# A change to a kernel

A Trainium2 kernel in raw Bass for eight cores. Each change is traced through the code before it is run; then its result is given, and at the end why.

## The inputs

From the reference program:

~~~python
D_MODEL = 1024
BATCH = 8
SEQ = 2048
DEPTH = 4
GRID_W = 64
CTX_LEN = 256
N_MIXERS = 3
Q_BLOCK = 128
ROPE_THETA = 10000.0
EPS = 1e-6
N_MOD = 6
FFN_HIDDEN = -(-(8 * D_MODEL) // (3 * 256)) * 256
CONV_WIDTH = 3
GQA_HEAD_DIM = 128
GQA_HEADS = D_MODEL // GQA_HEAD_DIM
GQA_KV_HEADS = max(GQA_HEADS // 4, 1)
GQA_GROUP = GQA_HEADS // GQA_KV_HEADS
GQA_SCALE = GQA_HEAD_DIM ** -0.5
MLA_HEADS = D_MODEL // 128
MLA_NOPE = 128
MLA_ROPE = 64
MLA_V = 128
MLA_KV_RANK = D_MODEL // 4
MLA_Q_RANK = 3 * MLA_KV_RANK
MLA_SCALE = (MLA_NOPE + MLA_ROPE) ** -0.5
N_A = (DEPTH + 2) // 3
N_B = (DEPTH + 1) // 3
N_C = DEPTH // 3
def setup_inputs(seed: int = 0) -> dict:
    key = jax.random.key(seed)
    ks = iter(jax.random.split(key, 40))
    D = D_MODEL
    f32 = jnp.float32
    def w(shape, fan_in, mult=1.0):
        return jax.random.normal(next(ks), shape, f32) * (mult * fan_in ** -0.5)
    def gain(shape):
        return 1.0 + 0.02 * jax.random.normal(next(ks), shape, f32)
    return {
        'x': jax.random.normal(next(ks), (BATCH, SEQ, D), f32),
        'c': jax.random.normal(next(ks), (BATCH, D), f32),
        'ctx': jax.random.normal(next(ks), (BATCH, CTX_LEN, D), f32),
        'c_ctx': jax.random.normal(next(ks), (D,), f32),
        'ada_w': w((DEPTH, D, N_MOD * D), D, 0.5),
        'ada_b': 0.02 * jax.random.normal(next(ks), (DEPTH, N_MOD * D), f32),
        'norm1_g': gain((DEPTH, D)),
        'norm2_g': gain((DEPTH, D)),
        'ffn_w1': w((DEPTH, D, FFN_HIDDEN), D),
        'ffn_w3': w((DEPTH, D, FFN_HIDDEN), D),
        'ffn_w2': w((DEPTH, FFN_HIDDEN, D), FFN_HIDDEN),
        'conv_w_in': w((N_A, D, 3 * D), D),
        'conv_w': w((N_A, CONV_WIDTH, D), CONV_WIDTH),
        'conv_w_out': w((N_A, D, D), D),
        'gqa_wq': w((N_B, D, GQA_HEADS * GQA_HEAD_DIM), D),
        'gqa_wk': w((N_B, D, GQA_KV_HEADS * GQA_HEAD_DIM), D),
        'gqa_wv': w((N_B, D, GQA_KV_HEADS * GQA_HEAD_DIM), D),
        'gqa_q_norm': gain((N_B, GQA_HEAD_DIM)),
        'gqa_k_norm': gain((N_B, GQA_HEAD_DIM)),
        'gqa_wo': w((N_B, GQA_HEADS * GQA_HEAD_DIM, D), GQA_HEADS * GQA_HEAD_DIM),
        'mla_w_dq': w((N_C, D, MLA_Q_RANK), D),
        'mla_q_norm': gain((N_C, MLA_Q_RANK)),
        'mla_w_uq': w((N_C, MLA_Q_RANK, MLA_HEADS * (MLA_NOPE + MLA_ROPE)), MLA_Q_RANK),
        'mla_w_dkv': w((N_C, D, MLA_KV_RANK + MLA_ROPE), D),
        'mla_kv_norm': gain((N_C, MLA_KV_RANK)),
        'mla_w_ukv': w((N_C, MLA_KV_RANK, MLA_HEADS * (MLA_NOPE + MLA_V)), MLA_KV_RANK),
        'mla_wo': w((N_C, MLA_HEADS * MLA_V, D), MLA_HEADS * MLA_V),
        'final_g': gain((D,)),
    }
~~~

## The kernel

This version passes the check below. Parts that the changes do not touch are left out, as marked.

~~~python
import contextlib
import numpy as np
import ml_dtypes
import concourse.bass as bass
import concourse.mybir as mybir
from concourse.bass_utils import run_bass_kernel_spmd
F32 = mybir.dt.float32
BF16 = mybir.dt.bfloat16
AF = mybir.ActivationFunctionType
ALU = mybir.AluOpType
D = 1024
NT = 2304
NCTX = 256
SEQ = 2048
# ... lines 15 to 17 left out
TCH = [(0, 256), (256, 512), (768, 512), (1280, 512), (1792, 512)]
# ... lines 19 to 21 left out
NW = 6
VP = 130
FGROUPS = [list(range(0, 8)), list(range(8, 15)), list(range(15, 22))]
# ... lines 25 to 30 stand in the diff
def h_base(l, s):
    return 8 if (l, s) >= (2, 1) else 0
def u_at(l, c, n):
# ... lines 34 to 51 left out
    def up(self, event):
        n = self.n
        self.n += 1
        self.where[event] = (n // self.SPAN, n % self.SPAN + 1)
        return (self.sems[n // self.SPAN] if self.sems else None, 1)
    def at(self, event):
        if not self.sems:
            return (None, 0)
        i, v = self.where[event]
        return (self.sems[i], v)
class Waiter:
# ... lines 63 to 65 left out
    def wait_ge(self, sem, value):
        if value > 0 and self.met.get(id(sem), 0) < value:
            self.e.wait_ge(sem, value)
            self.met[id(sem)] = value
class Slots:
# ... lines 71 to 74 left out
    def take(self, left_by, among=None):
        among = tuple(among) if among is not None else tuple(range(self.n))
# ... lines 77 to 79 left out
        before = self.left[i]
        self.left[i] = left_by
        return i, before
class Quiet:
    def wait_ge(self, *a, **k):
        return self
# ... lines 86 to 92 stand in the diff
        self.loads = []
        self.bank = Slots(8)
        self.tf = Slots(3)
        self.tb = Slots(4)
        self.ob = Slots(2)
        self.pp = Slots(3)
# ... lines 99 to 107 stand in the diff
        self.squared = set()
        self.sq_by = {}
# ... lines 110 to 112 left out
        self.mod_done = {l: 0 for l in range(DEPTH)}
        self.build()
    def piece(self, kind, **k):
# ... lines 116 to 126 stand in the diff
    def ps(self, left_by, among=None):
        return self.bank.take(left_by, among if among is not None else self.MAIN)
    def ps2(self, left_by, firsts):
        b, bf = self.bank.take(left_by, firsts)
# ... lines 131 to 133 left out
    def spawn(self, line, gen, delay=0):
        self.side[line].append([gen, self.clock + delay])
        return gen
    def step(self, line, early=True):
        q = self.side[line]
        while q:
            if not early and q[0][1] > self.clock:
                return False
            try:
                q[0][1] = self.clock + (next(q[0][0]) or 0)
                return True
            except StopIteration:
                q.pop(0)
        return False
    def pump(self, k=1, lines=("next", "val", "out", "mod"), early=True):
        for got in range(k):
            for i in range(len(lines)):
                self.turn += 1
                if self.step(lines[self.turn % len(lines)], early):
                    break
            else:
                return got
        return k
    def complete(self, line, gen=None):
# ... lines 158 to 175 stand in the diff
        self.piece("sq", l=l, s=s, n=n, c=c, eng=eng)
        self.sq_by[(l, s, n, c)] = (eng, "sq", l, s, n, c)
# ... lines 178 to 183 stand in the diff
                    yield
            yield
        ss = self.ps(("dve", "hm") + key + (7,), self.FILL)
        self.piece("nss", l=l, s=s, n=n, ss=ss, sq=[self.sq_by[key + (c,)] for c in range(8)])
        yield
        self.need_mod(l, 3 * s + 1)
        self.piece("nr", l=l, s=s, n=n, ss=ss)
        for c in range(0, 8, 2):
            it = self.piece("nap", l=l, s=s, n=n, c=c, ss=ss)
            it["tm"] = [self.tf.take(("act", "h") + key + (c + q,)) for q in range(2)]
# ... lines 194 to 199 stand in the diff
                self.norm_begun.add((l, s, n))
                self.spawn("out", self.gen_norm(l, s, n))
    def need_norm(self, l, s, n):
        while (l, s, n) not in self.norm_done:
            self.step("out")
# ... lines 205 to 212 left out
    def ffn(self, l, chunks, then):
        early, late = self.split(l, 1, chunks)
        if l + 1 < DEPTH:
            self.spawn("mod", self.gen_mod(l + 1))
        else:
            self.piece("diag")
        for gi, grp in enumerate(FGROUPS):
# ... lines 220 to 230 left out
            first = 2 if gi == 0 and early and late else 0
# ... lines 232 to 245 left out
            for pi, pchunks in enumerate(passes):
                for d in range(8):
                    wt = self.load_w(("ffn_w2", l, grp[0] * 128, d * 128), len(grp) * 128, 128)
                    for n in pchunks:
# ... lines 250 to 257 left out
                        if pi == 1:
                            self.pump(1 if l + 1 < DEPTH else 2, ("out",))
                    if pi == 0:
                        self.pump(1)
                while pending:
                    self.square(*pending.pop(0))
                if pi == 0 and gi == 2:
                    if l + 1 < DEPTH:
                        self.spawn_norms(l + 1, 0, [n for n in pchunks if n in then])
                    else:
                        for n in pchunks:
                            self.spawn("out", self.gen_final(n))
    def conv(self, l, chunks):
        j = l // 3
        early, late = self.split(l, 0, chunks)
        self.need_mod(l, 1)
        self.piece("cpad", l=l)
# ... lines 275 to 281 stand in the diff
            it["px"] = self.ps(("act", "xs") + key)
# ... lines 283 to 288 stand in the diff
            it["pb"] = self.ps(("dve", "z") + key)
            it["a0"] = self.tf.take(("dve", "a1") + key)
# ... lines 291 to 297 stand in the diff
                u(c, 0, ws)
                z(c, 0, ws)
# ... lines 300 to 308 left out
        first = 0
        if l == 3:
            first = 2
# ... lines 312 to 342 left out
    def attn(self, l, chunks, heads, rate):
# ... lines 344 to 351 left out
        for i in range(len(stream) + KV_LAG):
# ... lines 353 to 366 left out
            if i >= KV_LAG:
# ... lines 368 to 370 left out
                self.piece("pv", l=l, h=h, n=n, p=p, pp=done[i - KV_LAG], v=heads[h]["v"], obf=obf,
                           first=p == 0, last=p == pairs - 1)
# ... lines 373 to 386 left out
        it = self.piece("otr", l=l, h=h, n=n, o=oslot, plane=plane)
# ... lines 388 to 411 left out
    def gen_pnr(self, l, who, wt, gcol, plane, order=(1, 2, 3, 4, 0)):
# ... lines 413 to 434 left out
        for i in range(len(order) + 1):
# ... lines 436 to 442 left out
            yield 1
    def rope_piece(self, l, who, n, rows, src, plane, ready, rm):
        key = (l, who, n)
        it = self.piece("rope", l=l, who=who, n=n, rows=rows, src=src, plane=plane, ready=ready, rm=rm)
        it["b"] = self.ps(("dve", "rb") + key, self.side_banks)
        it["ta"] = self.tf.take(("dve", "rope") + key)
        it["tb"] = self.tf.take(("dve", "rope") + key)
    def gen_gv(self, l, g, wt, groups):
        for j0, nj in groups:
            for j in (j0, j0 + nj - 1):
                self.need_norm(l, 0, chunk_of(j * 128))
            it = self.piece("gv", l=l, g=g, j0=j0, nj=nj, w=wt)
            it["b"] = self.ps(("act", "gv", l, g, j0), self.side_banks)
            wt["last"] = ("pe", "gv", l, g, j0)
            yield
# ... lines 458 to 463 stand in the diff
        def make(h):
            def gen():
                wq = self.load_w(("gqa_wq", 0, 0, h * 128), D, 128)
                yield from self.gen_pnr(l, ("q", h), wq, VOFF["gqn"], QP[h % 4])
# ... lines 468 to 470 left out
        wk0, wv0, wq0, wk1, wv1 = [self.load_w(x, D, 128) for x in (
            ("gqa_wk", 0, 0, 0), ("gqa_wv", 0, 0, 0), ("gqa_wq", 0, 0, 0), ("gqa_wk", 0, 0, 128), ("gqa_wv", 0, 0, 128))]
        for order, groups in (((1, 2, 0), GVG[:3]), ((3, 4), GVG[3:])):
            for line, who, wt, g, plane in (("next", ("k", 0), wk0, "gkn", 8), ("alt", ("q", 0), wq0, "gqn", QP[0]),
                                            ("next", ("k", 1), wk1, "gkn", 9)):
                self.spawn(line, self.gen_pnr(l, who, wt, VOFF[g], plane, order))
            for g, wt in ((0, wv0), (1, wv1)):
                self.spawn("val", self.gen_gv(l, g, wt, groups))
            while self.side["next"] or self.side["alt"] or self.side["val"]:
                self.pump(1, ("next", "out", "alt", "val"))
        self.attn(l, chunks, heads, 1.0)
    def gen_mla_head(self, l, h, chunks, kv, q):
        par = h % 2
        if q:
            wt = self.load_w(("mla_w_uq", 0, 0, h * 192), 768, 128)
            for n in chunks:
                while h >= 3 and ((h - 3) // 2, n) not in self.projected:
                    self.step("out")
                it = self.piece("mk", l=l, h=h, n=n, w=wt, src=tuple(range(8, 14)), plane=self.mla_q(h), what="Q",
                                ready=("dve", "lat", l, 0, 5, n))
# ... lines 491 to 510 left out
        if kv:
            wt = self.load_w(("mla_w_ukv", 0, 0, h * 256), 256, 256)
            for n in ALL5:
                it = self.piece("mk", l=l, h=h, n=n, w=wt, src=(14, 15), plane=par, what="K",
                                ready=("dve", "lat", l, 1, 1, n))
# ... lines 516 to 525 left out
    def mla(self, l, chunks):
# ... lines 527 to 530 left out
        for which, (wname, cols, base, gcol, parts) in enumerate((
                ("mla_w_dq", 6, 8, VOFF["mqn"], ([n for n in early if n], late)), ("mla_w_dkv", 2, 14, VOFF["mkvn"], (ALL5,)))):
# ... lines 533 to 556 left out
        wt = self.load_w(("mla_w_dkv", 0, 0, 256), D, 64)
# ... lines 558 to 573 left out
        self.spawn("next", heads[0]["make"]())
        self.complete("next")
        self.attn(l, chunks, heads, 1.34)
    def gen_final(self, n):
        ss = self.ps(("act", "rstd", n), self.FILL)
        self.piece("fss", n=n, ss=ss)
        yield
        for t in range(4):
            for half in range(2):
                it = self.piece("fx", n=n, t=t, half=half)
                eng = "act" if half == 0 else "dve"
                it["b"] = self.ps((eng, "fo", n, half, t), self.FILL if n < 3 else None)
                it["o"] = self.fo.take(("out", n, half, t))
                yield
    def build(self):
        for j in range(3):
# ... lines 590 to 601 stand in the diff
            if kind == 0:
                self.conv(l, chunks)
            elif kind == 1:
# ... lines 605 to 608 left out
        for n in (3, 4):
            self.spawn("out", self.gen_final(n))
        self.complete("out")
def _rope_tables():
    rows = np.repeat(np.arange(SEQ // 64, dtype=np.float32), 64)
    cols = np.tile(np.arange(64, dtype=np.float32), SEQ // 64)
# ... lines 615 to 630 left out
def _consts():
    ident = np.eye(128, dtype=np.float32)
# ... lines 633 to 646 left out
class Program:
    def __init__(self):
# ... lines 649 to 658 left out
        self.wd = {
# ... lines 660 to 671 left out
            "mla_w_dkv": inp("mla_w_dkv", [1, D, 320]),
            "mla_w_ukv": inp("mla_w_ukv", [1, 256, 2048]),
            "mla_wo": inp("mla_wo", [1, D, D]),
        }
        self.out = nc.dram_tensor("out", [SEQ, D], F32, kind="ExternalOutput").ap()
# ... lines 677 to 679 left out
    def up(self, *event):
        return self.tally[event[0]].up(event)
    def at(self, event):
        if event is None:
            return (None, 0)
        return self.tally[event[0]].at(event)
    def pl(self, i, n):
        t0, sz = TCH[n]
# ... lines 688 to 694 stand in the diff
    def vt(self, i):
        return self.VT[:, i:i + 1]
    def sp_program(self, e):
        w = Waiter(e)
        e.dma_start(out=self.ident[:], in_=self.ident_d).then_inc(self.s_const, 16)
        e.dma_start(out=self.CB[:], in_=self.cb_d).then_inc(self.s_const, 16)
        for it in self.plan.order:
            k = it["kind"]
            if k == "vec":
                j = it["j"]
                e.dma_start(out=self.VST[:, j, :], in_=self.vecs[j * 128:(j + 1) * 128, :]).then_inc(self.s_vec[j], 16)
            elif k == "xin":
                j = it["j"]
# ... lines 708 to 716 stand in the diff
                    w.wait_ge(*self.at(("dve", "rc", 1, ("q", 7), 4)))
                for u in range(2):
# ... lines 719 to 727 left out
        for slot in sorted(self.out_n):
            w.wait_ge(self.s_out[slot], self.out_n[slot])
    def at_out(self, event):
        if event is not None and event[0] == "out":
# ... lines 732 to 736 left out
    def pool_program(self, e):
        w = Waiter(e)
        for ld in self.plan.loads:
            name, i, r0, c0 = ld["src"]
# ... lines 741 to 746 stand in the diff
        ones = self.CB[:, 0, :]
        w.wait_ge(self.s_const, 32)
        def weights(ld):
            w.wait_ge(self.s_w[ld["slot"]], ld["val"])
            return self.wv(ld)
        for it in self.plan.order:
            k = it["kind"]
            if k == "vec":
# ... lines 755 to 758 left out
                e.transpose(self.PS[b][:, 0:128], self.VST[:, j, :], self.ident[:]).then_inc(*self.up("pe", "vec", j))
            elif k == "xin":
                j = it["j"]
                w.wait_ge(self.s_x[j % 4], 16 * (j // 4 + 1))
                for half in range(2):
                    b, bf = it["b%d" % half]
# ... lines 765 to 780 stand in the diff
                b, bf = it["ss"]
                w.wait_ge(*self.at(bf))
                for c in range(8):
                    w.wait_ge(*self.at(it["sq"][c]))
                    m = e.matmul(self.PS[b][:, 0:sz], ones, self.pl(h_base(l, s) + c, n), start=c == 0, stop=c == 7)
                m.then_inc(*self.up("pe", "ss", l, s, n))
            elif k == "fss":
# ... lines 788 to 793 left out
                for t in range(4):
                    for c in range(8):
                        m = e.matmul(self.PS[b][:, t:t + 1], self.PL[:, 8 + c, t0 + t * 128:t0 + (t + 1) * 128], self.CB[:, 0, 0:1],
                                     start=t == 0 and c == 0, stop=t == 3 and c == 7, skip_group_check=True)
# ... lines 798 to 851 left out
            elif k == "proj":
# ... lines 853 to 855 left out
                w.wait_ge(*self.at(it["ready"]))
                w.wait_ge(*self.at(bf))
                np_ = len(it["planes"])
                for q, plane in enumerate(it["planes"]):
                    ld, row, col = it["ws"][q]
# ... lines 861 to 873 left out
            elif k == "pnr2":
# ... lines 875 to 879 left out
                e.matmul(self.PS[b][:, 0:sz], ones, self.TB[it["sq"][0]][:, 0:sz], start=True, stop=True).then_inc(*self.up("pe", "qss", l, who, n))
# ... lines 881 to 885 left out
            elif k == "rope":
                l, who, n, rows = it["l"], it["who"], it["n"], it["rows"]
                sz = TCH[n][1]
                b, bf = it["b"]
                w.wait_ge(*self.at(it["ready"]))
# ... lines 891 to 905 left out
            elif k == "s":
# ... lines 907 to 911 left out
                else:
                    w.wait_ge(*self.at(("act", "mk", l, h, "Q", n)))
                    w.wait_ge(*self.at(("dve", "rope", l, ("pe", h), n)))
# ... lines 915 to 918 left out
                for t in range(2):
# ... lines 920 to 923 left out
                    else:
                        w.wait_ge(*self.at(("act", "mk", l, h, "K", tn)))
                        w.wait_ge(*self.at(("dve", "rope", l, "kpe", tn) if tn else ("act", "mpe", l, "kpe", 0)))
# ... lines 927 to 930 left out
            elif k == "pv":
                l, h, n, p = it["l"], it["h"], it["n"], it["p"]
                sz = TCH[n][1]
                w.wait_ge(*self.at(("dve", "ones")))
# ... lines 935 to 957 left out
            elif k == "mk":
# ... lines 959 to 962 left out
                w.wait_ge(*self.at(it["ready"]))
# ... lines 964 to 1000 left out
            elif k == "latss":
# ... lines 1002 to 1004 left out
                if it["first"]:
                    w.wait_ge(*self.at(af))
                w.wait_ge(*self.at(("act", "latq", l, which, c, n)))
                e.matmul(self.PS[a][:, 0:sz], ones, self.TB[it["sq"]][:, 0:sz], start=it["first"], stop=it["last"]).then_inc(*self.up("pe", "latss", l, which, c, n))
    def act_program(self, e):
        w = Waiter(e)
        for it in self.plan.order:
            k = it["kind"]
            if k == "cond":
                w.wait_ge(*self.at(("dve", "vec", 0)))
                e.activation(self.condT[:, :, 0], self.VT[:, 0:8], AF.Silu).then_inc(*self.up("act", "cond0"))
                e.activation(self.condT[:, :, 1], self.VT[:, 8:16], AF.Silu).then_inc(*self.up("act", "cond"))
            elif k == "xin":
                j = it["j"]
                b = it["b1"][0]
# ... lines 1020 to 1031 stand in the diff
                    for ev in self.x_ready(l, s, n, c):
                        w.wait_ge(*self.at(ev))
                    t0, sz = TCH[n]
                    e.activation(self.pl(h_base(l, s) + c, n), self.XT[:, c, t0:t0 + sz], AF.Square).then_inc(*self.up("act", "sq", l, s, n, c))
            elif k == "nr":
# ... lines 1037 to 1041 left out
                e.activation(b, b, AF.Ln, scale=1.0 / D, bias=self.epsT[:, 0:1]).then_inc(*self.up("act", "ln", l, s, n))
                w.wait_ge(*self.at(("act", "ln", l, s, n)))
                e.activation(b, b, AF.Exp, scale=-0.5).then_inc(*self.up("act", "r", l, s, n))
            elif k == "nap":
# ... lines 1046 to 1052 stand in the diff
                    w.wait_ge(*self.at(("dve", "hm", l, s, n, c)))
                    e.activation(self.pl(h_base(l, s) + c, n), self.TF[it["tm"][q][0]][:, 0:sz], AF.Identity,
                                 scale=self.MOD[:, l, (3 * s + 1) * 8 + c, j:j + 1], bias=self.MOD[:, l, 3 * s * 8 + c, j:j + 1]).then_inc(*self.up("act", "h", l, s, n, c))
            elif k == "fss":
# ... lines 1057 to 1059 left out
                e.activation(b, b, AF.Ln, scale=1.0 / D, bias=self.epsT[:, 0:1]).then_inc(*self.up("act", "rln", n))
# ... lines 1061 to 1084 left out
            elif k == "cz":
# ... lines 1086 to 1092 left out
                e.activation(self.TF[slot][:, 0:sz], self.FP[:, o - 1:o - 1 + sz], AF.Copy,
                             scale=self.vt(VOFF["convw"] + (l // 3) * 24 + c)).then_inc(*self.up("act", "a0", l, c, n))
            elif k == "pnr1":
# ... lines 1096 to 1103 left out
                e.activation(self.TB[slot][:, 0:sz], self.PS[it["b"][0]][:, 0:sz], AF.Copy, scale=self.vt(it["gcol"])).then_inc(*self.up("act", "qg", l, who, n))
            elif k == "pnr2":
# ... lines 1106 to 1111 left out
                e.activation(rs, self.PS[it["b"][0]][:, 0:sz], AF.Ln, scale=1.0 / 128, bias=self.epsT[:, 0:1]).then_inc(*self.up("act", "qln", l, who, n))
# ... lines 1113 to 1119 left out
            elif k == "s":
# ... lines 1121 to 1126 left out
                e.activation(self.PP[slot][:, :, 0:sz], self.PSA[:, b:b + 2, 0:sz], AF.Exp, scale=it["scale"]).then_inc(*self.up("act", "p", l, h, n, p))
# ... lines 1128 to 1132 left out
            elif k == "mpe":
# ... lines 1134 to 1136 left out
                if n == 0:
                    e.activation(self.PL[0:64, 6, 0:sz], self.PS[it["b"][0]][0:64, 0:sz], AF.Copy).then_inc(*self.up("act", "mpe", l, who, n))
# ... lines 1139 to 1142 left out
            elif k == "lat":
# ... lines 1144 to 1150 left out
                e.activation(self.pl(it["plane"], n), self.PS[b][:, 0:sz], AF.Copy, scale=self.vt(it["gcol"])).then_inc(*self.up("act", "latc", l, which, c, n))
# ... lines 1152 to 1156 left out
    def act_rstd(self, e, w, b, summed, lnt, out, outf, nfeat, sz, evln, evr):
        slot, sf = lnt
# ... lines 1159 to 1161 left out
        e.activation(self.TF[slot][:, 0:sz], self.PS[b][:, 0:sz], AF.Ln, scale=1.0 / nfeat, bias=self.epsT[:, 0:1]).then_inc(*self.up(*evln))
# ... lines 1163 to 1167 left out
    def x_ready(self, l, s, n, c):
        if s == 0 and l == 0:
            j = (TCH[n][0] + TCH[n][1]) // 128 - 1
            return [("dve", "xin", j), ("act", "xin", j)]
        if s == 0:
            return [("dve", "f2", l - 1, 2, c, n)]
        return [("dve", "po", l, {0: 0, 1: 3, 2: 3}[l % 3], c, n)]
# ... lines 1175 to 1181 stand in the diff
                j = it["j"]
                w.wait_ge(*self.at(("pe", "vec", j)))
                e.tensor_copy(self.VT[:, j * 128:min(338, (j + 1) * 128)], self.PS[it["b"][0]][:, 0:min(128, 338 - j * 128)]).then_inc(*self.up("dve", "vec", j))
            elif k == "xin":
                j = it["j"]
# ... lines 1187 to 1202 stand in the diff
                    for ev in self.x_ready(l, s, n, c):
                        w.wait_ge(*self.at(ev))
# ... lines 1205 to 1216 left out
            elif k == "diag":
# ... lines 1218 to 1220 left out
                for c in range(8):
                    m = e.tensor_scalar(self.FP[:, c * 128:(c + 1) * 128], self.ident[:], self.vt(VOFF["fing"] + c), None, ALU.mult)
# ... lines 1223 to 1236 left out
                e.tensor_tensor(self.pl(8 - h_base(l, 1) + it["fi"], n), self.TF[it["s1"][0]][:, 0:sz], self.PS[it["p3"][0]][:, 0:sz], ALU.mult).then_inc(*self.up("dve", "g", l, f, n))
            elif k == "f2":
# ... lines 1239 to 1245 stand in the diff
                e.scalar_tensor_tensor(xa, self.PS[it["b"][0]][:, 0:sz], self.mod_gate(l, 1, d, n), xa, ALU.mult, ALU.add).then_inc(*self.up("dve", "f2", l, gi, d, n))
            elif k == "proj":
# ... lines 1248 to 1263 stand in the diff
            elif k == "cu":
                l, c, n = it["l"], it["c"], it["n"]
# ... lines 1266 to 1270 left out
                if p >= 0:
                    last = 0 if n == 0 else min(n + 1, 4)
                    w.wait_ge(*self.at(("act", "a0", l, p, last)))
                    w.wait_ge(*self.at(("dve", "z", l, p, last)))
                e.tensor_tensor(self.FP[:, o:o + sz], self.PS[it["pc"][0]][:, 0:sz], self.TF[it["xs"][0]][:, 0:sz], ALU.mult).then_inc(*self.up("dve", "u", l, c, n))
            elif k == "cz":
# ... lines 1277 to 1279 left out
                wc = VOFF["convw"] + (l // 3) * 24 + c
# ... lines 1281 to 1284 left out
                e.scalar_tensor_tensor(self.TF[a1][:, 0:sz], self.FP[:, o:o + sz], self.vt(wc + 8), self.TF[a0][:, 0:sz],
                                       ALU.mult, ALU.add).then_inc(*self.up("dve", "a1", l, c, n))
                w.wait_ge(*self.at(it["a2"][1]))
                w.wait_ge(*self.at(("dve", "a1", l, c, n)))
                e.scalar_tensor_tensor(self.TF[a2][:, 0:sz], self.FP[:, o + 1:o + 1 + sz], self.vt(wc + 16), self.TF[a1][:, 0:sz],
                                       ALU.mult, ALU.add).then_inc(*self.up("dve", "a2", l, c, n))
# ... lines 1291 to 1293 left out
            elif k == "pnr2":
# ... lines 1295 to 1311 left out
                e.tensor_tensor(self.QA[ta][:, 0:sz], self.QA[ta][:, 0:sz], self.TF[tb][:, 0:sz], ALU.add).then_inc(*self.up("dve", "rc", l, who, n))
            elif k == "pnr3":
# ... lines 1314 to 1316 left out
                w.wait_ge(*self.at(("dve", "rc" if n else "ra", l, who, n)))
                e.tensor_tensor(self.pl(it["plane"], n), self.QA[it["ta"]][:, 0:sz], self.RS[it["rs"]][:, 0:sz], ALU.mult).then_inc(*self.up("dve", "qn", l, who, n))
            elif k == "rope":
                l, who, n, rows = it["l"], it["who"], it["n"], it["rows"]
# ... lines 1321 to 1325 left out
                w.wait_ge(*self.at(it["ready"]))
                w.wait_ge(*self.at(taf))
                e.tensor_tensor(self.TF[ta][0:rows, 0:sz], self.TB[it["src"]][0:rows, 0:sz], self.TAB[0:rows, 0, c0:c0 + sz], ALU.mult).then_inc(*self.up("dve", "ra", l, who, n))
                w.wait_ge(*self.at(tbf))
                w.wait_ge(*self.at(("pe", "rot", l, who, n)))
                e.tensor_tensor(self.TF[tb][0:rows, 0:sz], self.PS[it["b"][0]][0:rows, 0:sz], self.TAB[0:rows, 1, c0:c0 + sz], ALU.mult).then_inc(*self.up("dve", "rb", l, who, n))
                w.wait_ge(*self.at(("dve", "rb", l, who, n)))
                e.tensor_tensor(self.PL[0:rows, it["plane"], t0:t0 + sz], self.TF[ta][0:rows, 0:sz], self.TF[tb][0:rows, 0:sz], ALU.add).then_inc(*self.up("dve", "rope", l, who, n))
            elif k == "ofin":
# ... lines 1335 to 1337 left out
                rc = self.RCP[:, slot, 0:nq, :]
                w.wait_ge(*self.at(("pe", "pv", l, h, n, 8 if n else 0)))
                e.reciprocal(rc, self.OPS[:, 0:nq, 128:129]).then_inc(*self.up("dve", "rc", l, h, n))
                w.wait_ge(*self.at(sf))
                w.wait_ge(*self.at(("dve", "rc", l, h, n)))
                e.tensor_tensor(self.OB[slot][:, 0:nq, :], self.OPS[:, 0:nq, 0:128], rc.to_broadcast([128, nq, 128]), ALU.mult).then_inc(*self.up("dve", "on", l, h, n))
# ... lines 1344 to 1348 left out
            elif k == "mv":
                l, h, j0, nj = it["l"], it["h"], it["j0"], it["nj"]
                w.wait_ge(*self.at(("pe", "mv", l, h, j0)))
                e.tensor_copy(self.VX[:, it["v"], j0:j0 + nj, 0:128], self.PS[it["b"][0]][:, 0:nj * 128].rearrange("p (t d) -> p t d", d=128)).then_inc(*self.up("dve", "mv", l, h, j0))
            elif k == "latr":
# ... lines 1354 to 1356 left out
                for c in range(it["cols"]):
                    pa = self.pl(it["base"] + c, n)
                    e.tensor_tensor(pa, pa, self.RS[it["rs"][0]][:, 0:sz], ALU.mult).then_inc(*self.up("dve", "lat", l, which, c, n))
            elif k == "zero":
                l, plane = it["l"], it["plane"]
                w.wait_ge(*self.at(("pe", "rot", l, "kpe", 4)))
                e.memset(self.PL[64:128, plane, :], 0.0).then_inc(*self.up("dve", "zero", l, plane))
    def build(self):
        nc = self.nc
        with contextlib.ExitStack() as st:
            def sb(name, shape, dtype):
                return st.enter_context(nc.sbuf_tensor(name, shape, dtype))
            def sem(name):
                return st.enter_context(nc.semaphore(name))
            self.XT = sb("XT", [128, 8, NT], F32)
            self.PL = sb("PL", [128, NPL, NT], BF16)
# ... lines 1373 to 1387 stand in the diff
            self.VST = self.RS[0][:, 0:384].rearrange("p (s t) -> p s t", t=128)
            self.ident = sb("ident_sb", [128, 128], F32)
            self.CB = sb("CB", [128, 4, 128], BF16)
            self.VT = sb("VT", [128, 338], F32)
            self.condT = sb("condT", [128, 8, 2], BF16)
            self.MOD = sb("MOD", [128, DEPTH, 48, 2], F32)
            self.epsT = sb("epsT", [128, 1], F32)
# ... lines 1395 to 1397 left out
            self.OPS = PSA[:, 4:6, :].rearrange("p b (q t) -> p (b q) t", t=256)
            self.s_const = sem("const_in")
# ... lines 1400 to 1406 stand in the diff
                self.prev_o, self.out_n, self.out_at = {}, {}, {}
                run(Quiet())
            out_at = self.count_stores()
            for t in self.tally.values():
                t.sems = [sem("%s_done%d" % (t.name, i)) for i in range(t.n // t.SPAN + 1)]
# ... lines 1412 to 1420 left out
        n, at = {}, {}
        for it in self.plan.order:
# ... lines 1423 to 1428 left out
def _host_consts():
    if "c" not in _CACHE:
        ident, cb = _consts()
        _CACHE["c"] = (ident, cb, _rope_tables())
    return _CACHE["c"]
def make_in_maps(inputs, cores):
    ident, cb, rope = _host_consts()
# ... lines 1436 to 1476 left out
~~~

## The check

Each version is built for the chip and then run in the instruction-level simulator with its race detector on. The run must end, and the outputs must be finite and agree with the reference within bounds. A version can fail by a data race, a semaphore race, a deadlock, NaN or inf, wrong values, a read of memory that it has not written, or a refusal by the build. The simulator fills memory that was never written with NaN and refuses most reads of bytes that still belong to an earlier tile. The race detector takes semaphore waits and drains, with what follows from them, as order. Queue order serves between TensorE's matmuls and transposes, except in the row-tile case below; on another engine it does not order a compute instruction's write after an earlier compute instruction's read, whatever the distance. It also counts as data races, when nothing orders them, two engines on one PSUM bank and 32-partition quadrant, reads included; two matmuls from different row tiles of one tiling mode into one bank and quadrant; and two Pool instructions in which different Q7 cores both read or both write the same 16 partitions, the cores being counted from each operand's start partition. A wait on an engine's compute instruction covers its earlier compute instructions. Most reads of SBUF or PSUM bytes last written under another tensor's name are refused, padding included.

## Change 1, to the kernel above

~~~diff
--- before.py
+++ after.py
@@ -25,6 +25,9 @@
 GVG = [(0, 4), (4, 4), (8, 2), (10, 4), (14, 4)]
 DVE_SQ = (1, 3, 6)
 KV_LAG = 2
+RINGS = {"w": (0, NW), "m": (NW, 3), "p": (NW + 3, 16)}
+NBUF = NW + 19
+MROW = 2312
 VOFF = {"c": 0, "cctx": 8, "adab": 16, "n1g": 208, "n2g": 240, "convw": 272, "fing": 320,
         "gqn": 328, "gkn": 329, "mqn": 330, "mkvn": 336}
 VROWS = 384
@@ -86,7 +89,8 @@
     then_inc = matmul = transpose = activation = tensor_tensor = tensor_scalar = wait_ge
     scalar_tensor_tensor = tensor_copy = reciprocal = memset = dma_start = wait_ge
 class Plan:
-    MAIN = (0, 1, 2, 3, 4, 5)
+    MAIN = (0, 1, 2, 3, 4)
+    MODB = (5,)
     FILL = (6, 7)
     def __init__(self):
         self.order = []
@@ -99,9 +103,11 @@
         self.rs = Slots(2)
         self.qa = Slots(4)
         self.fo = Slots(6)
-        self.w_last = [None] * NW
-        self.w_count = [0] * NW
-        self.side = {"next": [], "alt": [], "val": [], "out": [], "mod": []}
+        self.w_last = [None] * NBUF
+        self.w_count = [0] * NBUF
+        self.w_turn = {"w": 0, "m": 0, "p": 0}
+        self.x_tiles = 0
+        self.side = {"x": [], "next": [], "alt": [], "val": [], "out": [], "mod": []}
         self.turn = 0
         self.clock = 0
         self.side_banks = self.MAIN
@@ -116,11 +122,13 @@
         k["kind"] = kind
         self.order.append(k)
         return k
-    def load_w(self, src, rows, cols):
-        slot = len(self.loads) % NW
+    def load_w(self, src, rows, cols, ring="w", ready=None):
+        first, size = RINGS[ring]
+        slot = first + self.w_turn[ring] % size
+        self.w_turn[ring] += 1
         self.w_count[slot] += 16
         w = {"src": src, "rows": rows, "cols": cols, "slot": slot, "val": self.w_count[slot],
-             "before": self.w_last[slot], "last": None}
+             "before": self.w_last[slot], "ready": ready, "last": None}
         self.w_last[slot] = w
         self.loads.append(w)
         return w
@@ -158,18 +166,22 @@
         while self.side[line] and (gen is None or gen in [x[0] for x in self.side[line]]):
             self.step(line)
     def gen_mod(self, l):
-        for fc in range(48):
-            wt = self.load_w(("ada_w", l, 0, fc * 128), D, 128)
-            ev = ("act", "mod", l, fc)
-            b, bf = self.ps(ev)
-            wt["last"] = ("pe", "mod", l, fc)
-            self.piece("mod", l=l, fc=fc, w=wt, b=b, bf=bf)
-            if fc in (15, 39):
-                self.piece("modp", l=l, sub=0 if fc == 15 else 1)
-            self.mod_done[l] = fc + 1
-            yield
+        ready = {0: ("pe", "xin", 14), 1: None, 2: ("dve", "rc", 1, ("q", 7), 4), 3: ("dve", "rope", 2, ("pe", 7), 4)}[l]
+        for v in range(6):
+            b = None
+            for q in range(8):
+                wt = self.load_w(("ada_w", l, q * 128, v * 1024), 128, 1024, *(("p",) if l == 0 and v < 2 else ("m", ready)))
+                if q == 0:
+                    b = self.ps(("dve", "mod", l, v), self.MODB)
+                wt["last"] = ("pe", "mod", l, v, q)
+                self.piece("mod", l=l, v=v, q=q, w=wt, b=b[0], bf=b[1])
+                if q == 7:
+                    self.mod_done[l] = v + 1
+                    if v in (1, 4):
+                        self.piece("modp", l=l, sub=v // 4)
+                yield
     def need_mod(self, l, v):
-        while self.mod_done[l] < (v + 1) * 8:
+        while self.mod_done[l] < v + 1:
             self.step("mod")
     def square(self, l, s, n, c, eng):
         self.squared.add((l, s, n))
@@ -178,6 +190,8 @@
     def gen_norm(self, l, s, n):
         key = (l, s, n)
         if key not in self.squared:
+            if l == 0:
+                self.need_x(n)
             for c in range(8):
                 self.square(l, s, n, c, "dve" if c in DVE_SQ else "act")
                 if c == 3:
@@ -194,6 +208,16 @@
             if c == 6:
                 self.norm_done.add(key)
             yield
+    def gen_x(self):
+        for j in range(18):
+            it = self.piece("xin", j=j)
+            it["b0"] = self.ps(("dve", "xin", j))
+            it["b1"] = self.ps(("act", "xin", j))
+            self.x_tiles = j + 1
+            yield
+    def need_x(self, n):
+        while self.x_tiles * 128 < TCH[n][0] + TCH[n][1]:
+            self.step("x")
     def spawn_norms(self, l, s, chunks):
         for n in chunks:
             if (l, s, n) not in self.norm_begun:
@@ -275,7 +299,7 @@
         def cw(c):
             return [self.load_w(("conv_w_in", j, 0, o + c * 128), D, 128) for o in (0, D, 2 * D)]
         def u(c, n, ws):
-            self.need_norm(l, 0, min(n + 1, 4) if l == 0 and c == 0 else n)
+            self.need_norm(l, 0, n)
             key = (l, c, n)
             it = self.piece("cu", l=l, c=c, n=n, wc=ws[1], wx=ws[2])
             it["pc"] = self.ps(("dve", "u") + key)
@@ -283,6 +307,8 @@
             it["xs"] = self.tf.take(("dve", "u") + key)
             ws[1]["last"] = ("pe", "pc") + key
             ws[2]["last"] = ("pe", "px") + key
+            if l == 0 and c == 0:
+                self.pump(6, ("x", "out"))
         def z(c, n, ws):
             key = (l, c, n)
             it = self.piece("cz", l=l, c=c, n=n, wb=ws[0])
@@ -291,7 +317,7 @@
             it["a1"] = self.tf.take(("dve", "a2") + key)
             it["a2"] = self.tf.take(("dve", "z") + key)
             ws[0]["last"] = ("pe", "pb") + key
-            if n % 2 == 0:
+            if n % 2 == 0 and (l, c) != (0, 0):
                 self.pump(1)
         def begin(c, ws):
             if 0 in chunks:
@@ -458,6 +484,7 @@
     def gqa(self, l, chunks):
         early, late = self.split(l, 0, chunks)
         self.piece("tables", l=l, which=0)
+        self.piece("ones")
         QP = (10, 11, 12, 13)
         self.pair_w = {}
         self.projected = set()
@@ -590,12 +617,14 @@
             it = self.piece("vec", j=j)
             it["b"] = self.ps(("dve", "vec", j))
         self.piece("cond")
-        for j in range(18):
-            it = self.piece("xin", j=j)
-            it["b0"] = self.ps(("dve", "xin", j))
-            it["b1"] = self.ps(("act", "xin", j))
         lat = [1, 2, 3, 4]
+        self.spawn("x", self.gen_x())
         self.spawn("mod", self.gen_mod(0))
+        for j in range(4):
+            self.step("x")
+        for c in range(8):
+            self.square(0, 0, 0, c, "dve" if c in DVE_SQ else "act")
+        self.need_mod(0, 1)
         for l in range(DEPTH):
             kind = l % 3
             chunks = ALL5 if l < 2 else lat
@@ -688,7 +717,7 @@
         return self.PL[:, i, t0:t0 + sz]
     def wv(self, w):
         kc = w["rows"] // 128
-        return self.WR[w["slot"]][:, 0:kc * w["cols"]].rearrange("p (c n) -> p c n", n=w["cols"])
+        return self.WBUF[w["slot"]][:, 0:kc * w["cols"]].rearrange("p (c n) -> p c n", n=w["cols"])
     def mod_gate(self, l, s, d, n):
         j = 1 if n == 0 else 0
         return self.MOD[:, l, (3 * s + 2) * 8 + d, j:j + 1]
@@ -708,9 +737,10 @@
                 src = self.ctx[j * 128:(j + 1) * 128, :] if j < 2 else self.x[(j - 2) * 128:(j - 1) * 128, :]
                 if j >= 4:
                     w.wait_ge(*self.at(("pe", "xin", j - 4)))
-                e.dma_start(out=self.XST[:, j % 4, :], in_=src).then_inc(self.s_x[j % 4], 16)
+                e.dma_start(out=self.XST[j % 4], in_=src).then_inc(self.s_x[j % 4], 16)
             elif k == "tables":
                 l, base = it["l"], 2 * it["which"]
+                w.wait_ge(*self.at(("pe", "mod", l, 5, 7)))
                 w.wait_ge(*self.at(("dve", "z", 0, 7, 4)))
                 w.wait_ge(*self.at(("act", "a0", 0, 7, 4)))
                 if it["which"] == 1:
@@ -741,6 +771,8 @@
             src = self.wd[name][i][r0:r0 + ld["rows"], c0:c0 + ld["cols"]].rearrange("(c p) n -> p c n", p=128)
             if ld["before"] is not None:
                 w.wait_ge(*self.at(ld["before"]["last"]))
+            if ld["ready"] is not None:
+                w.wait_ge(*self.at(ld["ready"]))
             e.dma_start(out=self.wv(ld), in_=src).then_inc(self.s_w[ld["slot"]], 16)
     def pe_program(self, e):
         w = Waiter(e)
@@ -765,16 +797,17 @@
                     w.wait_ge(*self.at(bf))
                     for q in range(4):
                         c = half * 4 + q
-                        m = e.transpose(self.PS[b][:, q * 128:(q + 1) * 128], self.XST[:, j % 4, c * 128:(c + 1) * 128], self.ident[:])
+                        m = e.transpose(self.PS[b][:, q * 128:(q + 1) * 128], self.XST[j % 4][:, c * 128:(c + 1) * 128], self.ident[:])
                     m.then_inc(*(self.up("pe", "xin0", j) if half == 0 else self.up("pe", "xin", j)))
             elif k == "mod":
-                l, fc = it["l"], it["fc"]
+                l, v, q = it["l"], it["v"], it["q"]
                 wt = weights(it["w"])
                 w.wait_ge(*self.at(("act", "cond")))
                 w.wait_ge(*self.at(it["bf"]))
-                for q in range(8):
-                    m = e.matmul(self.PS[it["b"]][:, 0:2], wt[:, q, :], self.condT[:, q, :], start=q == 0, stop=q == 7)
-                m.then_inc(*self.up("pe", "mod", l, fc))
+                for f in range(8):
+                    m = e.matmul(self.PS[it["b"]][:, f * 2:f * 2 + 2], wt[:, 0, f * 128:(f + 1) * 128], self.condT[:, q, :],
+                                 start=q == 0 and f == 0, stop=q == 7 and f == 7, skip_group_check=True)
+                m.then_inc(*self.up("pe", "mod", l, v, q))
             elif k == "nss":
                 l, s, n = it["l"], it["s"], it["n"]
                 sz = TCH[n][1]
@@ -1020,12 +1053,6 @@
                 w.wait_ge(*self.at(("pe", "xin", j)))
                 e.activation(self.XT[:, 4:8, j * 128:(j + 1) * 128], self.PS[b][:, :].rearrange("p (c t) -> p c t", t=128),
                              AF.Copy).then_inc(*self.up("act", "xin", j))
-            elif k == "mod":
-                l, fc = it["l"], it["fc"]
-                w.wait_ge(*self.at(("dve", "vec", 2)))
-                w.wait_ge(*self.at(("pe", "mod", l, fc)))
-                o = VOFF["adab"] + l * 48 + fc
-                e.activation(self.MOD[:, l, fc, :], self.PS[it["b"]][:, 0:2], AF.Identity, bias=self.vt(o)).then_inc(*self.up("act", "mod", l, fc))
             elif k == "sq":
                 l, s, n, c = it["l"], it["s"], it["n"], it["c"]
                 if it["eng"] == "act":
@@ -1046,7 +1073,7 @@
                 l, s, n = it["l"], it["s"], it["n"]
                 sz = TCH[n][1]
                 j = 1 if n == 0 else 0
-                w.wait_ge(*self.at(("act", "mod", l, (3 * s) * 8 + 7)))
+                w.wait_ge(*self.at(("dve", "mod", l, 3 * s)))
                 w.wait_ge(*self.at(("dve", "mp", l, s)))
                 for q in range(2):
                     c = it["c"] + q
@@ -1175,7 +1202,6 @@
     def dve_program(self, e):
         w = Waiter(e)
         e.memset(self.epsT[:], EPS).then_inc(*self.up("dve", "eps"))
-        e.memset(self.VX[:, :, :, 128:129], 1.0).then_inc(*self.up("dve", "ones"))
         for it in self.plan.order:
             k = it["kind"]
             if k == "vec":
@@ -1187,16 +1213,27 @@
                 w.wait_ge(*self.at(("pe", "xin0", j)))
                 e.tensor_copy(self.XT[:, 0:4, j * 128:(j + 1) * 128],
                               self.PS[it["b0"][0]][:, :].rearrange("p (c t) -> p c t", t=128)).then_inc(*self.up("dve", "xin", j))
+            elif k == "mod":
+                l, v, q = it["l"], it["v"], it["q"]
+                if q == 7:
+                    o = VOFF["adab"] + l * 48 + v * 8
+                    w.wait_ge(*self.at(("dve", "vec", 2)))
+                    w.wait_ge(*self.at(("pe", "mod", l, v, 7)))
+                    e.tensor_tensor(self.MOD[:, l, v * 8:v * 8 + 8, :], self.PS[it["b"]][:, 0:16].rearrange("p (c j) -> p c j", j=2),
+                                    self.VT[:, o:o + 8].rearrange("p (c j) -> p c j", j=1).to_broadcast([128, 8, 2]),
+                                    ALU.add).then_inc(*self.up("dve", "mod", l, v))
             elif k == "modp":
                 l, sub = it["l"], it["sub"]
                 v = 1 if sub == 0 else 4
-                w.wait_ge(*self.at(("act", "mod", l, v * 8 + 7)))
-                w.wait_ge(*self.at(("dve", "vec", 2)))
+                w.wait_ge(*self.at(("dve", "mod", l, v)))
                 og = VOFF["n1g" if sub == 0 else "n2g"] + l * 8
                 for j in range(2):
                     m = e.scalar_tensor_tensor(self.MOD[:, l, v * 8:v * 8 + 8, j], self.MOD[:, l, v * 8:v * 8 + 8, j], 1.0, self.VT[:, og:og + 8],
                                                ALU.add, ALU.mult)
                     m.then_inc(*self.up("dve", "mp%d" % j if j == 0 else "mp", l, sub))
+            elif k == "ones":
+                w.wait_ge(*self.at(("pe", "xin", 17)))
+                e.memset(self.VX[:, :, :, 128:129], 1.0).then_inc(*self.up("dve", "ones"))
             elif k == "sq":
                 l, s, n, c = it["l"], it["s"], it["n"], it["c"]
                 if it["eng"] == "dve":
@@ -1239,7 +1276,7 @@
                 l, gi, d, n = it["l"], it["gi"], it["d"], it["n"]
                 t0, sz = TCH[n]
                 w.wait_ge(*self.at(("pe", "f2", l, gi, d, n)))
-                w.wait_ge(*self.at(("act", "mod", l, 40 + d)))
+                w.wait_ge(*self.at(("dve", "mod", l, 5)))
                 if gi > 0:
                     w.wait_ge(*self.at(("dve", "f2", l, gi - 1, d, n)))
                 xa = self.XT[:, d, t0:t0 + sz]
@@ -1248,16 +1285,15 @@
                 l, part, d, n = it["l"], it["part"], it["d"], it["n"]
                 t0, sz = TCH[n]
                 w.wait_ge(*self.at(("pe", "po", l, part, d, n)))
-                w.wait_ge(*self.at(("act", "mod", l, 16 + d)))
+                w.wait_ge(*self.at(("dve", "mod", l, 2)))
                 if part > 0:
                     w.wait_ge(*self.at(("dve", "po", l, part - 1, d, n)))
                 xa = self.XT[:, d, t0:t0 + sz]
                 e.scalar_tensor_tensor(xa, self.PS[it["b"][0]][:, 0:sz], self.mod_gate(l, 0, d, n), xa, ALU.mult, ALU.add).then_inc(*self.up("dve", "po", l, part, d, n))
             elif k == "cpad":
                 l = it["l"]
-                if l == 0:
-                    w.wait_ge(*self.at(("pe", "xin", 17)))
-                else:
+                if l == 3:
+                    w.wait_ge(*self.at(("pe", "mod", 3, 5, 7)))
                     w.wait_ge(*self.at(("dve", "rope", 2, ("pe", 7), 4)))
                 for i, col in enumerate((0, 257, 258, 2307) if l == 0 else (0, 2049, 2052, 4101)):
                     e.memset(self.FP[:, col:col + 1], 0.0).then_inc(*self.up("dve", "pad%d" % i if i < 3 else "pad", l))
@@ -1373,15 +1409,19 @@
             FPT = sb("FP", [128, UW], F32)
             self.FP = FPT[:, :]
             self.TAB = FPT[:, 0:2 * SEQ].rearrange("p (u t) -> p u t", t=SEQ)
-            self.XST = FPT[:, 0:2 * SEQ].rearrange("p (s t) -> p s t", t=1024)
             self.FO = FPT[:, 1024:4096].rearrange("p (s t) -> p s t", t=512)
             self.QA = [self.PL[:, 14 + i // 2, i % 2 * 1024:i % 2 * 1024 + 1024].bitcast(F32) for i in range(4)]
-            self.VX = sb("VX", [128, 2, 18, VP], BF16)
-            self.WR = [sb("WR%d" % i, [128, 1024], BF16) for i in range(NW)]
+            VXT = sb("VX", [128, 2 * 18 * VP], BF16)
+            self.VX = VXT[:, :].rearrange("p (v t d) -> p v t d", v=2, d=VP)
+            self.WBUF = [sb("WR%d" % i, [128, 1024], BF16) for i in range(NW)]
+            self.WBUF += [FPT[:, MROW + i * 512:MROW + (i + 1) * 512].bitcast(BF16) for i in range(3)]
+            self.WBUF += [self.PL[:, 8 + i // 2, i % 2 * 1024:i % 2 * 1024 + 1024] for i in range(16)]
             self.TF = [sb("TF%d" % i, [128, 512], F32) for i in range(3)]
             self.TB = [sb("TB%d" % i, [128, 512], BF16) for i in range(4)]
             self.OB = [sb("OB%d" % i, [128, 4, 128], BF16) for i in range(2)]
-            self.PP = [sb("PP%d" % i, [128, 2, 512], BF16) for i in range(3)]
+            PPT = sb("PP", [128, 3 * 1024], BF16)
+            self.PP = [PPT[:, i * 1024:(i + 1) * 1024].rearrange("p (t q) -> p t q", t=2) for i in range(3)]
+            self.XST = [VXT[:, 0:2048].bitcast(F32), VXT[:, 2048:4096].bitcast(F32), FPT[:, MROW:MROW + 1024], PPT[:, 0:2048].bitcast(F32)]
             self.RS = [sb("RS%d" % i, [128, 512], F32) for i in range(2)]
             self.RCP = sb("RCP", [128, 2, 4, 1], F32)
             self.RST = sb("RST", [128, 4, 4], F32)
@@ -1400,7 +1440,7 @@
             self.s_vec = [sem("vec_in%d" % j) for j in range(3)]
             self.s_x = [sem("x_in%d" % j) for j in range(4)]
             self.s_rope = sem("rope_in")
-            self.s_w = [sem("w_in%d" % j) for j in range(NW)]
+            self.s_w = [sem("w_in%d" % j) for j in range(NBUF)]
             self.s_out = [sem("out_done%d" % j) for j in range(6)]
             programs = (self.pe_program, self.act_program, self.dve_program, self.sp_program, self.pool_program)
             for run in programs:
~~~

### Trace

1. Hunks in order.
 - Constants: rings w (slots 0-5), m (6-8), p (9-24); NBUF 25; MROW 2312.
 - Plan: MAIN becomes banks 0-4, MODB is bank 5; per-ring counters; line "x".
 - `load_w`: takes ring and `ready`.
 - `gen_mod`: 6 v by 8 q pieces of 128x1024 weights; `need_mod` counts v.
 - `gen_norm`, `gen_x`, `need_x`: x tiles on demand.
 - conv: pump changes for (l, c) = (0, 0).
 - gqa: piece "ones". build: four x steps, squares of chunk 0, `need_mod(0, 1)`.
 - SP: XST list, extra tables wait. Pool: `ready` wait. PE: mod with 8 column pairs in one bank.
 - ACT: mod removed, nap waits on DVE. DVE: mod add, modp, "ones", f2, proj, cpad waits.
 - Buffers: WBUF over FP and PL, XST over VX, FP and PP; 25 weight semaphores.

2. Ring arithmetic. For l = 0, v = 0 and 1 give 16 loads for the 16 p slots, each used once. Slot i is plane 8 + i//2, columns 0-1023 or 1024-2047, inside NT = 2304. Slots m are FP columns 2312-2823, 2824-3335 and 3336-3847; the l = 3 pad at column 4101 shows that FP is longer. `wv` needs kc*cols = 1*1024 bf16 elements, which is 512 fp32 columns. Sizes agree.

3. Does a p load collide with conv outputs in planes 8-15? The h planes of layer 0 are 0-7, since `h_base(0, 0)` is 0. Any later write into 8-15 depends on conv projections. `need_mod(0, 1)` in build puts all 16 mod pieces ahead of those on PE, and a wait on a PE instruction covers earlier ones. No overlap in time.

4. XST[2] is FP 2312-3335, the bytes of m slots 0 and 1. Its tiles are j = 2, 6, 10, 14. The l = 0 m loads carry `("pe", "xin", 14)`, so the last transpose from there precedes the DMA. For l = 1 `ready` is None, but `before` is the l = 0 load of the same slot, and Pool waits for its `last`. The bytes are safe.

5. Can that `ready` make a cycle? Pool issues loads in plan order, so an m load placed before xin 14 on PE would block its own mod piece ahead of xin 14. In build only v = 0, 1 are stepped, ending at `need_mod(0, 1)`. In conv with c = 0, `self.pump(6, ("x", "out"))` leaves "mod" alone, and z pumps only when `(l, c) != (0, 0)`. `u(0, 4)` needs norm 4, hence `need_x(4)`: 1792 + 512 = 2304 = 18 tiles. So m loads follow xin 17 along the printed paths. The driver loop of conv is left out.

6. x tiles. Four steps give tiles 0-3; chunk 0 needs 2, so the early squares read XT through `x_ready` j = 1. Chunk 1 needs 6, chunk 3 needs 14, and `need_x` runs before their squares. SP reuses slot j%4 after `("pe", "xin", j - 4)`, which itself waited for `s_x`. For j = 17, slot 1 waits on xin 13. The semaphore never has two loads outstanding.

7. Other XST homes. VX elements 0-4095 of 4680 hold tiles 0 and 1. "ones" now waits for xin 17 before the memset. The V columns are written from PE results issued after xin 17. PP elements 0-2047 are written by `Exp` of scores, also later on PE. `pv` still waits on `("dve", "ones")`. Each alias is a view of one tensor, so no byte changes name.

8. FP at layer 0: pads 0, 257, 258, 2307 and the u columns stay below 2308, under MROW, so the removed `("pe", "xin", 17)` wait of cpad protected only the old XST. At l = 3, cpad waits for `("pe", "mod", 3, 5, 7)` and the last rope, which covers the m region and TAB.

9. TAB is FP 0-4095 and covers the m ring. Tables wait for `("pe", "mod", l, 5, 7)`, covering the layer's own mods. The l = 2 m loads wait for `rc` of q head 7, chunk 4, after the layer-1 TAB reads in DVE order; the l = 3 loads wait for the last rope of layer 2. Both directions are ordered.

10. Is mod(1) fully planned before the layer-1 tables, mod(2) before the second, mod(3) before cpad? If pieces remained after that point on PE, the new waits would form a cycle. mod(l+1) is spawned in `ffn`, takes 48 steps as before, and shows 24 pass-0 pumps; the pumps of the up-projection and build's tail are left out. This cannot be closed from printed lines, nor is any failing count visible.

11. PSUM accumulation. `start=q == 0 and f == 0` clears bank 5 once; columns for f > 0 find clear bits and overwrite, and q = 1..7 add. The Trainium skill's PSUM page states this rule for groups sharing a bank. Bank 5 is outside MAIN and FILL, so no other printed use clears it mid-group, except OPS (banks 4 and 5) in attention. If mods are complete by attention, PE's later scores wait on DVE work following the mod add; the next mods follow output transposes and projections that depend on `ofin`. The next v waits on `("dve", "mod", l, v)` through `bf`, which also prevents a PE/DVE bank conflict.

12. Operands. The add reads PSUM [128, 8, 2] and VT broadcast to [128, 8, 2]; one PSUM input, fp32, legal on VectorE. Bias offset 16 + l*48 + v*8 ends at 208; `vec 2` is waited for. modp waits on its own engine's mod; its dropped `vec 2` wait was done at q = 7 earlier on DVE. nap waits on shift `3 * s` and on "mp"; f2 waits on v = 5, proj on v = 2. These replace the ACT events one for one.

13. Weights: `wt[:, 0, f * 128:...]` of rows q*128 and columns v*1024 is feature block v*8 + f, paired with `condT[:, q, :]`. Same product as before. Slot semaphores rise only after the previous user finished, 16 at a time.

14. Space stays as it was, since VX and PP are only reshaped. Nineteen more semaphores are asked for; SPAN is left out, so the total cannot be formed.

15. Weighing: no printed line yields a race, a wrong value or a stale read. The riskiest access is the m DMA into FP over XST[2], closed by `("pe", "xin", 14)`. The remaining doubt is a deadlock if a layer's mods are not all planned before its tables or cpad. The forecast is a pass.

Verdict before the run: it passes the check (chance of passing: 73 in 100).

### Result

The version passed the check. It also gave the right result on a Trainium2 chip.

## Why change 1 passed

A near version deadlocked:

~~~text
DeadlockException: Deadlock detected!
simulate(): machine quiescent with 5 timeline(s) still parked — deadlock:
  Core 0: PE waits for PL, PL waits for PE.
  Core 0: PE is stuck at I-347 (EventSemaphore, just before kernel.py:808): w_in6 (Sem115) is 0 and must be >= 16. PL I-37905 (DMACopy, kernel.py:776) would add 16, but comes 1 instruction after I-37904, where PL is stuck; 58 more instructions would add to it.
  Core 0: PL is stuck at I-37904 (EventSemaphore, just before kernel.py:776): pe_done0 (Sem140) is 42 and must be >= 60. PE I-355 (Matmult, kernel.py:808) would add 1, but comes 8 instructions after I-347, where PE is stuck; 2957 more instructions would add to it.
[cut]
~~~

From that version to this one:

~~~diff
--- before.py
+++ after.py
@@ -318,5 +318,5 @@
             it["a2"] = self.tf.take(("dve", "z") + key)
             ws[0]["last"] = ("pe", "pb") + key
-            if n % 2 == 0:
+            if n % 2 == 0 and (l, c) != (0, 0):
                 self.pump(1)
         def begin(c, ws):
~~~

The fragile place is an `m` load planned before tile 14. `load_w` queues Pool's DMA in plan order, and for layer 0 `gen_mod` gives each `m` load `ready` = `("pe", "xin", 14)`. PE also works in plan order: a mod piece that uses such a load, placed ahead of `xin` 14, waits for weights that Pool may not yet fetch. That rule follows from the code.

The near version's `z` pumped at every even `n`. `pump` defaults to lines that include "mod" but not "x", so during `c == 0` it could plan such a piece while tiles were outstanding. Its message shows the cycle. PE waits for `w_in6` to reach 16, and slot 6 is the first `m` slot. Pool is stuck one instruction before that DMA, with `pe_done0` at 42 of 60. The 58 later increments make this slot 6's first load: there are 32 + 3 * 48 = 176 `m` loads over three slots, so 59 fall to slot 6. The message gives only the number 60, but the code settles that it stands for `xin` 14: a slot's first load has no `before`, so its `ready` is the only wait that Pool can be at there.

Here `if n % 2 == 0 and (l, c) != (0, 0):` removes that pump, and `u` pumps only `("x", "out")` there. By chunk 4, `need_x` has planned all 18 tiles. The simulator and the chip both ran this version cleanly.

The trace in hindsight. The forecast was right. Step 5 decided it: it named the very cycle the near version fell into and closed it with `(l, c) != (0, 0)`. Step 12 has one false phrase, "replace the ACT events one for one": `proj` and `f2` waited on `16 + d` and `40 + d`, eight events a layer each, and now wait on one event each, v = 2 and v = 5. The step's other counts hold. Step 7's "hold tiles 0 and 1" says too little: those are slots 0 and 1 of `XST`, which take every tile with `j % 4` of 0 or 1, up to 17. Step 5 leaned on the conv driver, step 10 on left-out pumps, and step 11 guessed at what orders attention's use of banks 4 and 5 after the mod add. The clean run settles that step 10's possible cycle does not occur, and that the detector found no conflict on bank 5.

To carry over. When a weight load gains a wait on a later event of the engine that consumes it, check each call that can plan its consumer, default arguments included, and confirm that the awaited event is always planned first.
